# A change to a kernel

A Trainium2 kernel in raw Bass. Each change is traced through the code before it is run; then its result is given, and at the end why.

## The inputs

From the reference program:

~~~python
D_MODEL = 2048
BATCH = 1
SEQ = 256
DEPTH = 1
DEC_BATCH = 8
DEC_SEQ = 4
PAST_LEN = 2048
PAGE_SIZE = 128
N_HEADS = 16
N_KV_HEADS = 4
HEAD_DIM = 64
Q_GROUP = N_HEADS // N_KV_HEADS
ATTN_WIDTH = N_HEADS * HEAD_DIM
KV_WIDTH = N_KV_HEADS * HEAD_DIM
WINDOW = 128
ATTN_BLOCK = 128
ROPE_THETA = 10000.0
POOL_WINDOWS = (2, 4, 8, 16)
N_POOL_GROUPS = 4
POOL_WIDTH = D_MODEL // 2
POOL_GROUP = POOL_WIDTH // N_POOL_GROUPS
POOL_OUT_GROUP = D_MODEL // N_POOL_GROUPS
POOL_HIST = max(POOL_WINDOWS) - 1
IN_WIDTH = ATTN_WIDTH + 2 * KV_WIDTH + POOL_WIDTH + 2 * D_MODEL
PEER_HEADS = 8
N_KEYS = 128
N_EXPERTS = N_KEYS * N_KEYS
D_KEY = 256
HALF_KEY = D_KEY // 2
PEER_TOPK = 16
PEER_CHUNK = 128
ALPHA = (2.0 * DEPTH) ** 0.25
BETA = (8.0 * DEPTH) ** -0.25
LN_EPS = 1e-5
NEG_INF = -1e30
kernel_name = 'hybrid_pool_swa_peer_decode_step'
_drawn_inputs = setup_inputs
def setup_inputs(seed: int = 0) -> dict:
    key = jax.random.key(seed)
    ks = jax.random.split(key, 24)
    f32 = jnp.float32
    buf = min(WINDOW, PAST_LEN)
    nrm = lambda k, shape, scale: jax.random.normal(k, shape, f32) * scale
    return {
        'x_prompt': nrm(ks[0], (BATCH, SEQ, D_MODEL), 1.0),
        'x_sample': nrm(ks[1], (DEC_BATCH, DEC_SEQ, D_MODEL), 1.0),
        'cache_k': nrm(ks[2], (DEC_BATCH, buf, N_KV_HEADS, HEAD_DIM), 1.0),
        'cache_v': nrm(ks[3], (DEC_BATCH, buf, N_KV_HEADS, HEAD_DIM), 1.0),
        'state_pool': nrm(ks[4], (DEC_BATCH, POOL_HIST, POOL_WIDTH), 1.0),
        'w_in': nrm(ks[5], (D_MODEL, IN_WIDTH), D_MODEL ** -0.5),
        'b_in': nrm(ks[6], (IN_WIDTH,), 0.02),
        'attn_sinks': nrm(ks[7], (N_HEADS,), 0.5),
        'w_attn_br': nrm(ks[8], (ATTN_WIDTH, D_MODEL), ATTN_WIDTH ** -0.5),
        'w_pool': nrm(ks[9], (N_POOL_GROUPS, POOL_GROUP, POOL_OUT_GROUP), POOL_GROUP ** -0.5),
        'pool_scale': 1.0 + nrm(ks[10], (N_POOL_GROUPS, POOL_OUT_GROUP), 0.1),
        'w_out': nrm(ks[11], (D_MODEL, D_MODEL), BETA * D_MODEL ** -0.5),
        'ln1_g': 1.0 + nrm(ks[12], (D_MODEL,), 0.02),
        'ln1_b': nrm(ks[13], (D_MODEL,), 0.02),
        'w_query': nrm(ks[14], (D_MODEL, PEER_HEADS * D_KEY), D_MODEL ** -0.5),
        'sub_keys': nrm(ks[15], (PEER_HEADS, 2, N_KEYS, HALF_KEY), HALF_KEY ** -0.5),
        'peer_u': nrm(ks[16], (N_EXPERTS, D_MODEL), D_MODEL ** -0.5),
        'peer_v': nrm(ks[17], (N_EXPERTS, D_MODEL), BETA),
        'ln2_g': 1.0 + nrm(ks[18], (D_MODEL,), 0.02),
        'ln2_b': nrm(ks[19], (D_MODEL,), 0.02),
    }
def setup_inputs(seed=0):
    import zlib
    import numpy as np
    out = dict(_drawn_inputs(seed))
    spreads = {}
    factors = {'b_in': 2.763, 'attn_sinks': 8.0, 'ln2_g': 2.841, 'ln2_b': 2.912}
    for name, (base, spread) in spreads.items():
        noise = np.random.default_rng([zlib.crc32(name.encode()), seed]).standard_normal(out[name].shape)
        drawn = base * np.exp(spread * noise) if base else spread * noise
        out[name] = __import__('jax').numpy.asarray(drawn.astype(out[name].dtype))
    for name, factor in factors.items():
        out[name] = (out[name] * factor).astype(out[name].dtype)
    return out
~~~

## The kernel

This version passes the check below. Parts that the changes do not touch are left out, as marked.

~~~python
from contextlib import ExitStack
import numpy as np
import concourse.bass as bass
from concourse import mybir
F32 = mybir.dt.float32
F32R = mybir.dt.float32r
U32 = mybir.dt.uint32
ALU = mybir.AluOpType
ACT = mybir.ActivationFunctionType
AX_X = mybir.AxisListType.X
P = 128
D = 2048
# ... lines 13 to 15 left out
T = SEQ + NS
# ... lines 17 to 25 left out
ALPHA = 2.0 ** 0.25
EPS = 1e-5
NEG = -1e30
SCALE = HD ** -0.5
KT = D // P
# ... lines 31 to 34 left out
PHASES = {"u": (8, 1), "kv": (4, 1), "q": (8, 1), "gates": (32, 1), "pool": (2, 8), "attn": (8, 2),
          "out": (16, 1), "query": (16, 1), "peer_u": (128, 1), "peer_v": (128, 2)}
UNIT0, OUT0 = {}, {}
_u = _o = 0
for _name, (_n, _k) in PHASES.items():
    UNIT0[_name], OUT0[_name] = _u, _o
# ... lines 41 to 56 stand in the diff
ROT = (0, 1, 3, 4)
KEY_BANK = (2, 5)
TW = T + 8
CONST = {}
_c = 0
for _name, _n in (("ident", 128), ("cos", T), ("sin", T), ("mask", 2 * WIN), ("smask", WIN + NS),
# ... lines 63 to 68 left out
for _name, _n in (("b_in", 52), ("scale", 16), ("sink", 16), ("ssink", 4), ("g1", 16), ("b1", 16),
# ... lines 70 to 96 left out
class Tally:
    def __init__(self, sem):
        self.sem, self.base, self.k = sem, 0, 0
    def inc(self, instruction):
        instruction.then_inc(self.sem, 1)
        self.k += 1
        return self.base + self.k
# ... lines 104 to 109 left out
def layer(nc, xT, w_in, w_pool, w_attn, w_out, w_query, keysT, peer_u, peer_v, vecs, consts,
# ... lines 111 to 113 left out
    with ctx:
        def sb(name, shape, dt=F32):
            return ctx.enter_context(nc.sbuf_tensor(name, shape, dt))
        def sem(name):
            return ctx.enter_context(nc.semaphore(name))
# ... lines 119 to 123 left out
        R = sb("R", [P, KT, T])
        ah = sb("a_hi", [P, KT, T], F32R)
        al = sb("a_lo", [P, KT, T], F32R)
        vec = sb("vec", [P, VECS])
        cst = sb("cst", [P, CONSTS])
        ones = sb("ones", [P, P])
        tiny = sb("tiny", [P, 2])
# ... lines 131 to 152 left out
        GG, o_front = carve(0, 32, T)
# ... lines 154 to 186 left out
        SQ = GG[:, 26:28, :]
        SUMF, SQF, FIRST, VAR, RS0 = (GG[:, n, :] for n in (22, 23, 24, 25, 28))
# ... lines 189 to 205 left out
        MEAN, o = carve(o, T)
# ... lines 207 to 211 left out
        GS, o_ab = carve(o_ab, TOKS, P)
        ps = ctx.enter_context(nc.psum_tensor("ps", [P, 8, 512], F32))
        SB4 = ps[:, 2:6, :]
        TB = ps[:, 6, :]
        OB = ps[:, 7, :]
# ... lines 217 to 222 stand in the diff
            return cst[:, CONST[name][0]:CONST[name][1]]
        def V(name):
            return vec[:, VEC[name][0]:VEC[name][1]]
        loaded = [sem(f"half_loaded_{n}") for n in range(4)]
        hi_ready, lo_ready = sem("hi_ready"), sem("lo_ready")
        outs_done = sem("outs_done")
        ev_act, ev_dve = sem("evicted_by_act"), sem("evicted_by_dve")
# ... lines 230 to 248 left out
        ln_pe, ln_dve, n_aff, n_hi, n_lo = (sem(n) for n in (
            "ln_pe", "ln_dve", "ln_scaled", "h_hi", "h_lo"))
        n_full, y_affine = sem("h_ready"), sem("y_affine_by_dve")
        ln_mean, ln_pcentred = sem("ln_mean"), sem("ln_centred_by_pool")
        ln_centred, ln_var, ln_sqrt, y_normed = (sem(n) for n in (
            "ln_centred", "ln_variance", "ln_sqrt", "y_normed"))
        shifted, squared, sq_added = sem("r_shifted"), sem("r_squared"), sem("square_added")
# ... lines 256 to 270 left out
        def bc(ap, axis, n):
            a = ap.unsqueeze(axis)
            shape = list(a.shape)
            shape[axis] = n
            return a.broadcast_to(shape)
        def block_piece(sp, b, s, n, i=None):
# ... lines 277 to 282 left out
            if n == 0 and i is not None:
                sp.wait_ge(act_ready, 8 * (2 * i + s + 1))
                for m in range(2):
                    sp.wait_ge(a_stored[m], 16 * (2 * i + s + 3) + 1)
            sp.dma_start(dst, src).then_inc(blk_in[s], 16)
        def gate_bank(j, t):
            return ps[:, 2 + 2 * (j % 2) + t // 2, 256 * (t % 2):256 * (t % 2) + 256].rearrange(
                "p (s e) -> p s e", s=2)
        def own_rows(t, odd):
            return t[64 * odd:64 * odd + 64, 8:16, SEQ:T].rearrange("p (a n) t -> p a n t", a=2)
        def own_cols(odd):
            return OB[64 * odd:64 * odd + 64, :].rearrange("p (a g n t) -> p a g n t", a=2, g=2, n=QG)[:, :, odd]
# ... lines 295 to 312 stand in the diff
            def add_square(e):
                ve.wait_ge(squared, KT * n + e + 1)
# ... lines 315 to 322 stand in the diff
            def low(e):
                if n == 0:
                    ve.wait_ge(gr_hi, e + 1)
                    ve.scalar_tensor_tensor(out=bl[:, e, 0:T], in0=R[:, e, :], scalar=V("g1")[:, e:e + 1],
                                            in1=bh[:, e, 0:T].bitcast(F32), op0=ALU.mult, op1=ALU.subtract)\
                        .then_inc(gr_lo, 1)
# ... lines 329 to 335 stand in the diff
            ve.tensor_tensor(FIRST, R[:, 0, :], R[:, 1, :], ALU.add).then_inc(ln_dve, 1)
            for e in range(2, 4):
                take(e)
            ve.wait_ge(ln_pe, 3 * n + 1)
# ... lines 340 to 384 stand in the diff
                else:
                    ve.wait_ge(ln_centred, own_tiles.index(e) + 1)
                ve.tensor_tensor(R[:, e, :], R[:, e, :], RSTD, ALU.mult).then_inc(n_aff, 1)
                if e - 2 >= AFFINE:
                    affine(e - 2)
            for e in range(KT - 2, KT):
                affine(e)
        def norm_pool(pool):
            pool.wait_ge(ln_mean, 2)
# ... lines 394 to 409 stand in the diff
                out = HO[c][r, P * (g // 2):P * (g // 2) + P]
                for kb, pr in enumerate(probs):
                    last = pe.matmul(out, VN[:, kb, g * HD:g * HD + HD], pr[:, g, :],
                                     start=(kb == 0), stop=(kb == len(probs) - 1))
            return last
        @block.sync
        def _(sp):
            def load(src, u0, i, j):
                for h in range(2):
                    sp.wait_ge(lo_ready, 2 * (u0 + j) + h - 3 + i * 4)
                    sp.dma_start(raw[:, j % 2, h * HU:h * HU + HU], src[:, h * HU:h * HU + HU])\
                        .then_inc(loaded[2 * (j % 2) + h], 16)
            def stream(src, u0, n, first=0):
                with sp.Fori(0, n // 2) as i:
                    for j in range(2):
                        load(src[first + 2 * i + j], u0, i, j)
            for q in range(PIECES):
                x, s = slice(2 * q, 2 * q + 2), slice(W8 * q, W8 * q + W8)
                sp.dma_start(R[:, x, :], xT[:, x, :]).then_inc(x_loaded[q], 16)
                for u in range(FIRST_UNITS):
                    sp.dma_start(first_w(u, raw, RAW2)[:, s], w_in[u, :, s]).then_inc(w_loaded[q][u], 16)
            sp.dma_start(vec[:, :], vecs).then_inc(vec_in, 16)
            for u in (4, 5):
                for h in range(2):
                    sp.wait_ge(w0_lo, FIRST_UNITS * (4 * h + 3) + u - 3)
                    sp.dma_start(raw[:, u % 2, h * HU:h * HU + HU], w_in[u, :, h * HU:h * HU + HU])\
                        .then_inc(loaded[2 * (u % 2) + h], 16)
            sp.dma_start(cst[:, :], consts).then_inc(consts_in, 16)
            sp.dma_start(SIN, stT).then_inc(state_in, 16)
            stream(w_in, 6, 18, first=6)
            sp.wait_ge(d_split, PG)
            sp.wait_ge(u_stored, 32)
            sp.wait_ge(q_rope, 2)
            sp.dma_start(KC, kcT).then_inc(caches_in, 16)
            sp.dma_start(VC, vc).then_inc(caches_in, 16)
# ... lines 445 to 448 left out
            sp.wait_ge(h_pv, 2 * QG)
            sp.wait_ge(kv_stored, 32)
            sp.dma_start(R[:, :, :], xT).then_inc(x_again, 16)
            stream(w_out, UNIT0["out"], 8)
            sp.wait_ge(ev_dve, DVE_EV0["attn"] + KT)
            sp.dma_start(SK, keysT).then_inc(keys_in, 16)
            stream(w_out, UNIT0["out"] + 8, 8, first=8)
            stream(w_query, UNIT0["query"], 16)
            stream(peer_u, UNIT0["peer_u"], (BLOCKS - 1) * 8)
            sp.wait_ge(g_stored, 64 * WITH + 65)
            for n in range(2):
                sp.wait_ge(a_stored[n], 33)
            for j in range(8):
                load(peer_u[(BLOCKS - 1) * 8 + j], UNIT0["peer_u"] + (BLOCKS - 1) * 8, 0, j)
                block_piece(sp, j // 4, j // 4, j % 4)
            with sp.Fori(0, BLOCKS // 2 - 1) as i:
                for s in range(2):
                    for j in range(8):
                        load(peer_v[16 * i + 8 * s + j], UNIT0["peer_v"] + 8 * s, 8 * i, j)
                        if j < 4:
                            block_piece(sp, 2 * i + s + 2, s, j, i)
            stream(peer_v, UNIT0["peer_v"] + 112, 16, first=112)
            for e in range(0, KT, 2):
                if e < AFFINE:
                    sp.wait_ge(y_normed, e + 2)
                else:
                    sp.wait_ge(y_affine, e + 2 - AFFINE)
                sp.dma_start(yT[:, e:e + 2, :], R[:, e:e + 2, :]).then_inc(stored, 16)
            sp.wait_ge(stored, 16 * (3 + KT // 2))
        @block.gpsimd
        def _(pool):
            def lower_half(j, h, mark):
                pool.wait_ge(hi_ready, mark)
                s = slice(h * HU, h * HU + HU)
                pool.tensor_tensor(wl[:, j, s], raw[:, j, s], wh[:, j, s].bitcast(F32),
                                   ALU.subtract).then_inc(lo_ready, 1)
# ... lines 485 to 494 left out
        def _(act):
            def hi(phase, i, j):
                units, per = PHASES[phase]
                act.wait_ge(outs_done, OUT0[phase] + (i + j) * per + 1)
                k = (j + 1) % 2
                for h in range(2):
                    act.wait_ge(loaded[2 * k + h], 16 * ((UNIT0[phase] - FIRST_UNITS) // 2 + (j + 1) // 2 + 1) + i * 8)
                    s = slice(h * HU, h * HU + HU)
                    act.activation(wh[:, k, s], raw[:, k, s], ACT.Copy).then_inc(hi_ready, 1)
            def wait_out(phase, n):
                act.wait_ge(outs_done, OUT0[phase] + n + 2)
            def units(phase, n, first, body, step=2):
                with act.Fori(0, n // step) as i:
                    for j in range(step):
                        hi(phase, first + step * i, j)
                        body(first + step * i, j)
# ... lines 511 to 513 left out
            for q in range(PIECES):
                x, s = slice(2 * q, 2 * q + 2), slice(W8 * q, W8 * q + W8)
                act.wait_ge(x_loaded[q], 16)
                act.activation(ah[:, x, :], R[:, x, :], ACT.Copy).then_inc(x_hi, 1)
# ... lines 518 to 524 left out
            def ev_u(i, j, bank=None):
                bank = j if bank is None else bank
                wait_out("u", i + j)
                bias = V("b_in")[:, bass.ds(i + j, 1)]
                act.activation(UP[:, bass.ds(i + j, 1), 16:16 + SEQ], ps[:, bank:bank + 1, 0:SEQ], ACT.Identity,
                               bias=bias)
                act.activation(US[:, bass.ds(i + j, 1), :, 16:20].rearrange("p a b s -> p (a b) s"),
                               ps[:, bank, SEQ:T].rearrange("p (b s) -> p b s", b=DB),
                               ACT.Identity, bias=bias).then_inc(ev_act, 1)
            act.wait_ge(outs_done, 2)
            for h in range(2):
                act.wait_ge(loaded[h], 16)
                s = slice(h * HU, h * HU + HU)
                act.activation(wh[:, 0, s], raw[:, 0, s], ACT.Copy).then_inc(hi_ready, 1)
# ... lines 539 to 541 left out
            act.activation(bh[:, :, T:T + 1], V("g1").unsqueeze(2), ACT.Copy).then_inc(gb_hi, 1)
            act.activation(bh[:, :, T + 1:T + 2], V("b1").unsqueeze(2), ACT.Copy).then_inc(gb_hi, 1)
            act.wait_ge(ev_act, 8)
            act.activation(HOUT.rearrange("p (a s) -> p a s", a=8), UP[:, :, 16 + SEQ - HIST:], ACT.Copy)\
                .then_inc(u_rows, 1)
            act.activation(UOUT.rearrange("p (a s) -> p a s", a=8 * DB),
                           US[:, :, :, 16:20].rearrange("p a b s -> p (a b) s"), ACT.Copy).then_inc(u_rows, 1)
            act.wait_ge(x_lo, 8)
            def ev_kv(i, j):
                wait_out("kv", i + j)
                act.activation(R[:, bass.ds(8 + i + j, 1), :], ps[:, j:j + 1, 0:T], ACT.Identity,
                               bias=V("b_in")[:, bass.ds(8 + i + j, 1)]).then_inc(ev_act, 1)
            def ev_q(i, j):
                wait_out("q", i + j)
                act.activation(R[:, bass.ds(i + j, 1), :], ps[:, j:j + 1, 0:T], ACT.Identity,
                               bias=V("b_in")[:, bass.ds(12 + i + j, 1)]).then_inc(ev_act, 1)
            def ev_gate(i, j):
                wait_out("gates", i + j)
                act.activation(GG[:, bass.ds(i + j, 1), :], ps[:, j % 2:j % 2 + 1, 0:T], ACT.Sigmoid,
                               bias=V("b_in")[:, bass.ds(20 + i + j, 1)]).then_inc(ev_act, 1)
# ... lines 562 to 570 left out
            for j in range(SAMPLE_UNITS):
                if j == 0:
                    act.wait_ge(v_turned, 1)
                    act.wait_ge(d_split, PG)
                    act.activation(VN, TB.rearrange("p (a b) -> p a b", a=2), ACT.Copy).then_inc(v_copied, 1)
                    act.activation(VS[0:NS, :], OB[0:NS, 0:KW], ACT.Copy).then_inc(v_copied, 1)
# ... lines 577 to 584 left out
                if j == 6:
                    act.wait_ge(s_pt, 1)
                    act.activation(CS, TB.rearrange("p (a b) -> p a b", a=4), ACT.Copy).then_inc(s_ptc, 1)
                    act.activation(SM[0:NS, 0:2, :].rearrange("p a b -> p (a b)"),
                                   ps[0:NS, 2, :], ACT.Copy).then_inc(s_ptc, 1)
                hi("gates", 0, j)
                if j == 7:
                    act.wait_ge(s_pv, 1)
                    for odd in range(2):
                        act.activation(own_rows(bh, odd), own_cols(odd), ACT.Copy).then_inc(s_oh, 1)
# ... lines 595 to 599 left out
            with act.Fori(0, QG) as m:
                first = SAMPLE_UNITS + HEAD_UNITS * m
                for j in range(HEAD_UNITS):
# ... lines 603 to 609 left out
                    if j in (3, 4, 5):
# ... lines 611 to 613 left out
                        act.activation(dst, TB.rearrange("p (a b) -> p a b", a=4), ACT.Copy).then_inc(h_ptc, 1)
# ... lines 615 to 619 left out
            act.dma_start(k_shift, k_nat[:, DS:, :]).then_inc(stored, 16)
            act.dma_start(v_shift, vc[DS:, :, :]).then_inc(stored, 16)
            act.dma_start(st_shift, st_nat[:, DS:, :]).then_inc(stored, 16)
            for j in range(2):
                hi("pool", 0, j)
# ... lines 625 to 645 stand in the diff
            ev_query(NHALF - 1)
            def ev_peer(i, j):
                wait_out("peer_u", 8 * i + j)
                if j % 4 == 0:
                    act.wait_ge(a_stored[j // 4], 16 * i + 1)
                act.activation(ST[:, j // 4, j % 4, :], ps[:, j % 2, 0:T], ACT.Gelu).then_inc(ev_act, 1)
            def store_half(i, half):
                act.wait_ge(ev_act, ACT_EV0["peer_u"] + 8 * i + 4 * half + 4)
# ... lines 654 to 680 left out
            with act.Fori(BEFORE + WITH + 1, BLOCKS) as i:
                peer_block(i)
            with act.Fori(0, 60) as i:
                for j in range(2):
                    hi("peer_v", 2 * i, j)
# ... lines 686 to 696 stand in the diff
                               bias=V("b2")[:, e:e + 1]).then_inc(y_normed, 1)
        @block.vector
        def _(ve):
            own = Tally(dve)
            def link(instruction):
                ve.wait_ge(dve, own.inc(instruction))
            for s in (h_prob, h_ol, g_ev):
                ve.sem_inc(s, 1)
            ve.memset(tiny[:, :], 0.0)
            ve.memset(ones[:, :], 1.0 / D).then_inc(ones_set, 1)
            ve.wait_ge(ones_set, 1)
            for q in range(PIECES):
                x, s = slice(2 * q, 2 * q + 2), slice(W8 * q, W8 * q + W8)
                ve.wait_ge(x_hi, q + 1)
                ve.tensor_tensor(al[:, x, :], R[:, x, :], ah[:, x, :].bitcast(F32), ALU.subtract).then_inc(x_lo, 1)
                for u in range(FIRST_UNITS):
                    ve.wait_ge(w0_hi, FIRST_UNITS * q + u + 1)
                    ve.tensor_tensor(first_w(u, wl, WL2)[:, s], first_w(u, raw, RAW2)[:, s],
                                     first_w(u, wh, WH2)[:, s].bitcast(F32), ALU.subtract).then_inc(w0_lo, 1)
# ... lines 716 to 719 left out
            ve.wait_ge(ev_act, 8)
            for n, name in enumerate(("g1", "b1")):
                ve.wait_ge(gb_hi, n + 1)
                ve.tensor_tensor(bl[:, :, T + n:T + n + 1], V(name).unsqueeze(2),
                                 bh[:, :, T + n:T + n + 1].bitcast(F32), ALU.subtract).then_inc(gb_lo, 1)
# ... lines 725 to 727 left out
            for g in range(PG):
# ... lines 729 to 748 left out
                ve.tensor_tensor(bl[:, t, 0:T], PD, bh[:, t, 0:T].bitcast(F32), ALU.subtract).then_inc(d_split, 1)
# ... lines 750 to 753 left out
            def rope(a, b, t0, t1, n, done):
# ... lines 755 to 761 left out
                last.then_inc(done, 1)
            ve.wait_ge(ev_act, 12)
# ... lines 764 to 766 left out
            for n in range(2):
                m = slice(2 * n, 2 * n + 2)
                ve.wait_ge(ev_act, ACT_EV0["q"] + 4 * n + 4)
                rope(qp[:, 0, m], qp[:, 1, m], RT[0][:, m], RT[1][:, m], 2, q_rope)
            def softmax(buf, n, sink, x, shifted):
                link(ve.tensor_reduce(SX[:, 0, x], buf[:, :, 0:n], AX_X, ALU.max))
                link(ve.tensor_tensor(SX[:, 0, x], SX[:, 0, x], sink, ALU.max))
                ve.tensor_tensor(SX[:, 1, x], sink, SX[:, 0, x], ALU.subtract).then_inc(shifted, 1)
                ve.tensor_tensor(buf[:, :, 0:n], buf[:, :, 0:n], bc(SX[:, 0, x], 2, n), ALU.subtract)\
                    .then_inc(shifted, 1)
            def divide(buf, n, x, exped, value, done):
# ... lines 778 to 781 left out
                ve.tensor_tensor(buf[:, :, 0:n], buf[:, :, 0:n], bc(SX[:, 3, x], 2, n), ALU.mult)\
                    .then_inc(done, 1)
# ... lines 784 to 815 left out
            join_halves(QS, lambda r, half: R[r, half:half + 1, :]).then_inc(h_q, 1)
            with ve.Fori(0, QG) as m:
# ... lines 818 to 827 left out
                join_halves(QS, lambda r, half: R[r, bass.ds(2 * m + 2 + half, 1), :]).then_inc(h_q, 1)
                for c, n in ((0, WIN), (1, 2 * WIN)):
                    divide(SM if c == 0 else SP_, n, slice(4 * c, 4 * c + 4), h_exp, 4 * m + 2 * c + 2, h_prob)
                for c in range(2):
                    ve.wait_ge(h_oh, 2 * m + c + 1)
                    ve.tensor_tensor(o_tiles(bl, m, c), HO[c].rearrange("p (a b) -> p a b", a=2),
                                     o_tiles(bh, m, c).bitcast(F32), ALU.subtract).then_inc(h_ol, 1)
                own.stop(QG)
            for o in range(16):
                ve.wait_ge(outs_done, OUT0["pool"] + o + 2)
                ve.scalar_tensor_tensor(out=GG[:, o, :], in0=ps[:, ROT[o % 4], 0:T], scalar=V("scale")[:, o:o + 1],
                                        in1=GG[:, o, :], op0=ALU.mult, op1=ALU.mult).then_inc(ev_dve, 1)
            ve.wait_ge(ev_dve, 16)
            with ve.Fori(0, 4) as i:
                own.start(i, 4 * 3)
                for j in range(4):
                    o = 4 * i + j
                    ve.wait_ge(outs_done, OUT0["attn"] + o + 2)
                    m = ps[:, ROT[j]:ROT[j] + 1, 0:T]
                    link(ve.tensor_tensor(m, m, GG[:, bass.ds(16 + o, 1), :], ALU.mult))
                    link(ve.tensor_tensor(m, m, GG[:, bass.ds(o, 1), :], ALU.add))
                    link(ve.tensor_copy(ah[:, bass.ds(o, 1), :], m))
                    ve.tensor_tensor(al[:, bass.ds(o, 1), :], m, ah[:, bass.ds(o, 1), :].bitcast(F32),
                                     ALU.subtract).then_inc(ev_dve, 1)
                own.stop(4)
            ve.wait_ge(x_again, 16)
            def take_out(e):
                ve.wait_ge(outs_done, OUT0["out"] + e + 2)
# ... lines 856 to 863 stand in the diff
                ve.tensor_copy(SC[:, :, l, :], ps[0:TC, KEY_BANK[l % 2], 0:CH * P].rearrange("p (c n) -> p c n", c=CH))\
                    .then_inc(sc_ev, 1)
            def ev_query(l):
                a = ps[:, ROT[l % 4], :]
                ve.wait_ge(outs_done, OUT0["query"] + l + 2)
                if l >= 2:
                    ve.wait_ge(ev_act, ACT_EV0["query"] + l - 1)
                link(ve.tensor_copy(gb[:, l % 2, :], a[:, T:T + 2]))
                link(ve.scalar_tensor_tensor(out=QT[:, l % 2, :], in0=MEAN, scalar=gb[:, l % 2, 0:1],
                                             in1=a[:, 0:T], op0=ALU.mult, op1=ALU.subtract))
                ve.tensor_tensor(QT[:, l % 2, :], QT[:, l % 2, :], RSTD, ALU.mult).then_inc(q_normed, 1)
            def h_tile(e):
                link(ve.tensor_tensor(R[:, e, :], R[:, e, :], LNP[0], ALU.subtract))
                ve.tensor_tensor(R[:, e, :], R[:, e, :], RSTD, ALU.mult).then_inc(n_aff, 1)
            def h_low(e):
                ve.wait_ge(n_full, e + 2)
                ve.tensor_tensor(al[:, e:e + 2, :], R[:, e:e + 2, :], ah[:, e:e + 2, :].bitcast(F32),
                                 ALU.subtract).then_inc(n_lo, 1)
            for l in range(NHALF):
# ... lines 883 to 892 stand in the diff
            ve.tensor_scalar(R[:, :, :], R[:, :, :], ALPHA, None, ALU.mult).then_inc(y_init, 1)
            ve.wait_ge(sc_ev, NHALF + 2)
            def hold(mark):
                ve.wait_ge(dve, mark)
                ve.tensor_copy(tiny[:, 1:2], tiny[:, 0:1])
            def top16(lists):
                def stage(make):
                    for n, (scores, best, index) in enumerate(lists):
                        for c in range(CH):
                            mark = own.inc(make(scores[:, c], best[:, c], index[:, c]))
# ... lines 903 to 953 left out
            e1, marks = ps[:, 6, :].rearrange("p (t e) -> p t e", t=TOKS), {}
# ... lines 955 to 962 left out
            def one_hots(i, j):
                ve.tensor_tensor(OH[:, j % 2, 0], iotas, spread(I2T, i, j), ALU.is_equal)
                ve.wait_ge(dve, marks["e1"])
# ... lines 966 to 968 left out
            def gate_step(i, j, ahead):
# ... lines 970 to 980 left out
                ve.tensor_tensor(to[:, :, :, TOKS * j:TOKS * j + TOKS].rearrange("p a e t -> p t (a e)"),
                                 both[:, :, 0, :], GS, ALU.add).then_inc(g_ev, 1)
# ... lines 983 to 994 left out
            def gate(s, e):
# ... lines 996 to 999 left out
                ve.tensor_tensor(bl[:, 8 * s + e, 0:T], AB[:, s, e, :], bh[:, 8 * s + e, 0:T].bitcast(F32),
                                 ALU.subtract).then_inc(act_ready, 1)
            def take(o, j, i):
                ve.wait_ge(outs_done, OUT0["peer_v"] + i + o + 2)
                ve.tensor_tensor(R[:, j, :], R[:, j, :], ps[:, ROT[(o + 2) % 4], 0:T], ALU.add).then_inc(ev_dve, 1)
# ... lines 1005 to 1009 left out
            def v_block(i, s):
                ve.wait_ge(blk_in[1 - s], 64 * (i + s + 1))
                ve.wait_ge(outs_done, OUT0["peer_v"] + 32 * i + 16 * s + 1)
                gate(1 - s, 0)
                for u in range(8):
                    if u < 7:
                        gate(1 - s, u + 1)
                    for j in range(2):
                        take(16 * s + 2 * u + j, 2 * u + j, 32 * i)
            with ve.Fori(0, BLOCKS // 2 - 1) as i:
                own.start(i, 32)
                for s in range(2):
                    v_block(i, s)
                own.stop(BLOCKS // 2 - 1)
            v_block(BLOCKS // 2 - 1, 0)
            def take_last(e):
# ... lines 1026 to 1034 stand in the diff
                out = ps[:, bank, 0:cols]
                for n, (t, k) in enumerate(tiles):
                    w = wh[:, slot, t * P:t * P + P]
                    if t % 8 == 0:
                        pe.wait_ge(hi_ready, 2 * u + t // 8 + 1)
# ... lines 1040 to 1043 left out
                for n, (t, k) in enumerate(tiles):
# ... lines 1045 to 1049 left out
            def a_op(t):
                return lambda k: t[:, k, 0:T]
            FULL = [(k, k) for k in range(KT)]
            def unit(phase, evicted, ev0, i, j, mh, ml, m_wait=None):
                pe.wait_ge(evicted, ev0 + i + j - 1)
                product(j % 2, j % 2, FULL, mh, ml, UNIT0[phase] + i + j, m_wait)
            def units(phase, n, first, evicted, ev0, t, step=2):
                with pe.Fori(0, n // step) as i:
                    for j in range(step):
                        unit(phase, evicted, ev0, first + step * i, j, a_op(t[0]), a_op(t[1]))
# ... lines 1060 to 1071 left out
            def first_low(q, u):
                pe.wait_ge(w0_lo, FIRST_UNITS * q + u + 1)
                for k in (2 * q, 2 * q + 1):
                    last = pe.matmul(ps[:, u, 0:T], first_w(u, wl, WL2)[:, k * P:k * P + P], ah[:, k, :],
                                     start=False, stop=(k == KT - 1))
                return last
            for q in range(PIECES - 1):
                for u in range(FIRST_UNITS):
                    first_products(q, u, ah, x_hi)
                    if u:
                        first_products(q, u - 1, al, x_lo)
                first_products(q, FIRST_UNITS - 1, al, x_lo)
                for u in range(FIRST_UNITS):
                    first_low(q, u)
            for u in range(FIRST_UNITS):
                first_products(PIECES - 1, u, ah, x_hi)
                first_products(PIECES - 1, u, al, x_lo)
                first_low(PIECES - 1, u).then_inc(outs_done, 1)
            for n in range(4):
# ... lines 1091 to 1098 stand in the diff
            pe.wait_ge(consts_in, 16)
            for c in range(2):
                for v in range(2):
                    pe.transpose(TB[:, (2 * c + v) * P:(2 * c + v + 1) * P], V2[:, v, c * P:c * P + P], ident)
            for v in range(2):
                last = pe.transpose(OB[0:NS, v * P:v * P + P], V2[:, v, SEQ:T], ident)
            last.then_inc(v_turned, 1)
            for j in range(SAMPLE_UNITS):
                if j == 3:
                    pe.wait_ge(q_side, 1)
                    pe.wait_ge(caches_in, 32)
                    for b in range(DB):
                        out = ps[:, 2, :].rearrange("p (n b i) -> p n b i", n=HEADS, b=DB)[:, :, b, :]
# ... lines 1112 to 1181 left out
            pe.wait_ge(ev_act, ACT_EV0["gates"] + 32)
            for u in range(2):
                for o in range(8):
                    n = 8 * u + o
                    if n >= 4:
                        pe.wait_ge(ev_dve, n - 3)
# ... lines 1188 to 1190 left out
            def pairs(phase, i, j, mh, ml, first=0):
                for o in range(2):
                    pe.wait_ge(ev_dve, DVE_EV0[phase] + 2 * i + 2 * j + o - 3)
# ... lines 1194 to 1198 left out
            def out_unit(i, j, m_wait=None):
                unit("out", ev_dve, DVE_EV0["out"], i, j, a_op(ah), a_op(al), m_wait=m_wait)
            out_unit(0, 0, m_wait=(ev_dve, DVE_EV0["attn"]))
# ... lines 1202 to 1219 left out
            def q_unit(i, j):
                l = 4 * i + j
                pe.wait_ge(ev_act, ACT_EV0["query"] + l - 3)
                product(ROT[j], j % 2, FULL, lambda k: bh[:, k, 0:T + 2], lambda k: bl[:, k, 0:T + 2],
                        UNIT0["query"] + l, cols=T + 2)
            def key_scores(l, j):
                pe.wait_ge(ev_act, ACT_EV0["query"] + l + 1)
# ... lines 1227 to 1229 left out
                for c in range(CH):
                    last = pe.matmul(ps[0:TC, b:b + 1, c * P:c * P + P], QT[:, j, c * TC:c * TC + TC], rhs,
                                     start=True, stop=True)
                last.then_inc(r_pe, 1)
            early, late = range(KT - 2), range(KT - 2, KT)
            pe.wait_ge(gb_lo, 2)
            for j in range(2):
# ... lines 1237 to 1243 stand in the diff
            for j in range(2):
                q_unit(0, 2 + j)
                key_scores(j, j)
            with pe.Fori(1, 4) as i:
                for j in range(4):
                    q_unit(i, j)
# ... lines 1250 to 1259 stand in the diff
                for j in range(8):
                    u_unit(8 * i, j)
            for j in range(8):
                if j == 6:
                    pe.wait_ge(r_idx, 1)
                    for src, dst in ((I1, ps[:, 4, :]), (I2, ps[:, 5, :]), (GA, ps[:, 6, :])):
                        for c in range(CH):
                            last = pe.transpose(dst[:, c * TC:c * TC + TC],
                                                src[:, c].rearrange("p h k -> p (h k)"), ident[0:TC, 0:TC])
                        last.then_inc(r_pe, 1)
                u_unit(8 * (BEFORE - 1), j)
# ... lines 1271 to 1287 left out
            def v_unit(i, s, j):
                if j == 1:
                    pe.wait_ge(ev_act, ACT_EV0["peer_u"] + 128)
                pairs("peer_v", 16 * i + 8 * s, j,
                      lambda k: bh[:, 8 * s + k, 0:T], lambda k: bl[:, 8 * s + k, 0:T], first=2)
            with pe.Fori(0, BLOCKS // 2 - 1) as i:
# ... lines 1294 to 1297 left out
            pe.wait_ge(act_ready, 8 * BLOCKS - 8)
            with pe.Fori(0, 4) as n:
                for j in range(2):
                    pairs("peer_v", 112 + 2 * n, j, a_op(bh), a_op(bl), first=2)
            pe.wait_ge(act_ready, 8 * BLOCKS)
            for j in range(8):
# ... lines 1304 to 1310 stand in the diff
           w_pool, pool_scale, w_out, ln1_g, ln1_b, w_query, sub_keys, peer_u, peer_v, ln2_g, ln2_b):
    import concourse.bacc as bacc
    from concourse.bass_utils import run_bass_kernel_spmd
    r = np.arange(32)
# ... lines 1315 to 1321 left out
    x = np.concatenate([np.asarray(x_prompt).reshape(SEQ, D), np.asarray(x_sample).reshape(NS, D)])
    (cache_k, cache_v, state_pool, w_in, b_in, attn_sinks, w_attn_br, w_pool, pool_scale, w_out, ln1_g, ln1_b,
     w_query, sub_keys, peer_u, peer_v, ln2_g, ln2_b) = (np.asarray(a) for a in (
         cache_k, cache_v, state_pool, w_in, b_in, attn_sinks, w_attn_br, w_pool, pool_scale, w_out, ln1_g,
         ln1_b, w_query, sub_keys, peer_u, peer_v, ln2_g, ln2_b))
    unit = KT * P
# ... lines 1328 to 1332 left out
        np.repeat(attn_sinks.reshape(KVH, QG).T, NS, axis=0),
        ln1_g.reshape(KT, P).T, ln1_b.reshape(KT, P).T, ln2_g.reshape(KT, P).T, ln2_b.reshape(KT, P).T], axis=1)
# ... lines 1335 to 1371 left out
~~~

## The check

Each version is built for the chip and then run in the instruction-level simulator with its race detector on. The run must end, and the outputs must be finite and agree with the reference within bounds. A version can fail by a data race, a semaphore race, a deadlock, NaN or inf, wrong values, a read of memory that it has not written, or a refusal by the build. The simulator fills memory that was never written with NaN and refuses most reads of bytes that still belong to an earlier tile.

## Change 1, to the kernel above

~~~diff
--- before.py
+++ after.py
@@ -41,16 +41,22 @@
     _u += _n
     _o += _n * _k
 UNITS = _u
+BLOCKS = 16
 ACT_EV0 = {"u": 0, "kv": 8, "q": 12, "gates": 20, "query": 52, "peer_u": 68}
 DVE_EV0 = {"pool": 0, "attn": 16, "out": 32, "peer_v": 48}
+NORM_EV0 = DVE_EV0["out"], DVE_EV0["peer_v"] + 16 * (BLOCKS - 1)
 SAMPLE_UNITS = 8
 HEAD_UNITS = (32 - SAMPLE_UNITS) // QG
-POOL_PAIRS = range(1, 8)
-AFFINE = 12
-BLOCKS = 16
+POOL_PAIRS = range(2, 8)
+AFFINE = 13
+TOK3 = T // 3
 BEFORE, WITH = 5, 9
 TOKS = T // (WITH * 8)
 TG = TOKS * 8
+H_FIRST = 2
+def h_pair(l):
+    e = 2 * (l - H_FIRST)
+    return range(e, e + 2) if 0 <= e < D // P else ()
 FIRST_UNITS = 4
 PIECES = 8
 W8 = KT * P // PIECES
@@ -217,6 +223,10 @@
         SUM, SUMSQ = ps[:, 2, 0:T], ps[:, 5, 0:T]
         LNP = (OB[:, 0:T], ps[:, 2, 0:T])
         TMP, RSTD = ps[:, 5, 0:T], TB[:, 0:T]
+        STAT = ps[0:TOK3, 3, 0:3], ps[0:TOK3, 4, 0:3]
+        S3 = GG[0:TOK3, 29, 128:146].rearrange("p (n c) -> p n c", c=3)
+        RP, RP1 = ps[0:TOK3, 4, 3:6], ps[0:TOK3, 4, 6:9]
+        ONE, DIAG = GG[0:TOK3, 29, 0:P], GG[0:TOK3, 30, :].rearrange("p (c t) -> p c t", c=3)
         HO = (OB[:, 0:256], OB[:, 256:512])
         ident = cst[:, CONST["ident"][0]:CONST["ident"][1]]
         def C(name):
@@ -295,18 +305,28 @@
         def o_tiles(t, m, c):
             return t[:, 8:16, c * P:c * P + P].rearrange("p (a b) t -> p a b t", a=2)[
                 :, :, bass.ds(m, 1), :].rearrange("p a b t -> p a (b t)")
-        def norm_first(ve, own, link, n, done, take):
+        def tile_shifted(engine, n, e):
+            if e < 4:
+                engine.wait_ge(shifted, 4 * n + e + 1)
+            else:
+                engine.wait_ge(ev_dve, NORM_EV0[n] + e + 1)
+        def norm_first(ve, own, link, n, take, scale):
+            marks, done = {}, NORM_EV0[n]
             def centre(e):
                 ve.wait_ge(ev_dve, done + e + 1)
                 ve.scalar_tensor_tensor(out=R[:, e, :], in0=TB[:, 0:T], scalar=-float(KT // 2), in1=R[:, e, :],
                                         op0=ALU.mult, op1=ALU.add).then_inc(shifted, 1)
+            def centre_ahead(e):
+                marks[e] = own.inc(ve.scalar_tensor_tensor(
+                    out=R[:, e, :], in0=TB[:, 0:T], scalar=-float(KT // 2) / scale, in1=R[:, e, :],
+                    op0=ALU.mult, op1=ALU.add))
             def add_sum(e):
-                ve.wait_ge(shifted, KT * n + e + 1)
+                tile_shifted(ve, n, e)
                 if e == 0:
                     marks["sum"] = own.inc(ve.tensor_copy(SUM, R[:, e, :]))
                     return
                 ve.wait_ge(dve, marks["sum"])
-                if e < KT - 1:
+                if e < KT - 2:
                     marks["sum"] = own.inc(ve.tensor_tensor(SUM, SUM, R[:, e, :], ALU.add))
                 else:
                     ve.tensor_tensor(SUMF, SUM, R[:, e, :], ALU.add).then_inc(ln_dve, 1)
@@ -315,8 +335,8 @@
                 if e == 0:
                     ve.tensor_copy(SUMSQ, SQ[:, 0]).then_inc(sq_added, 1)
                     return
-                ve.wait_ge(sq_added, (KT - 1) * n + e)
-                if e < KT - 1:
+                ve.wait_ge(sq_added, (KT - 2) * n + e)
+                if e < KT - 2:
                     ve.tensor_tensor(SUMSQ, SUMSQ, SQ[:, e % 2], ALU.add).then_inc(sq_added, 1)
                 else:
                     ve.tensor_tensor(SQF, SUMSQ, SQ[:, e % 2], ALU.add).then_inc(ln_dve, 1)
@@ -329,7 +349,6 @@
             def finish(e):
                 add_sum(e)
                 add_square(e)
-            marks = {}
             for e in range(2):
                 take(e)
             ve.wait_ge(ev_dve, done + 2)
@@ -340,45 +359,64 @@
             for e in range(4):
                 centre(e)
             for e in range(4, KT):
+                if e > 6:
+                    finish(e - 1)
+                centre_ahead(e)
+                ve.wait_ge(dve, marks[e])
                 take(e)
-                centre(e)
-                for f in {4: (0, 1), 5: (2, 3)}.get(e, (e - 2,)):
+                for f in {4: (0, 1), 5: (2, 3), 6: (4, 5)}.get(e, ()):
                     finish(f)
+                for f in {4: (0, 1), 5: (2, 3), 6: (4, 5)}.get(e, (e - 1,)):
                     low(f)
-            for e in range(KT - 2, KT):
-                finish(e)
-            for e in range(KT - 2, KT):
-                low(e)
+            low(KT - 1)
         def norm_tile(act, n, e):
-            act.wait_ge(shifted, KT * n + e + 1)
+            tile_shifted(act, n, e)
             if e >= 2:
-                act.wait_ge(sq_added, (KT - 1) * n + e - 1)
+                act.wait_ge(sq_added, (KT - 2) * n + e - 1)
             act.activation(SQ[:, e % 2], R[:, e, :], ACT.Square).then_inc(squared, 1)
             if n == 0:
                 act.activation(bh[:, e, 0:T], R[:, e, :], ACT.Copy, scale=V("g1")[:, e:e + 1]).then_inc(gr_hi, 1)
-        def norm_stats(ve, link, n):
-            ve.wait_ge(ln_pe, 3 * n + 2)
+        def norm_stats(ve, link):
+            ve.wait_ge(ln_pe, 2)
             ve.tensor_copy(MEAN, LNP[0]).then_inc(ln_mean, 1)
-            ve.wait_ge(ln_mean, n + 1)
+            ve.wait_ge(ln_mean, 1)
             link(ve.tensor_tensor(VAR, LNP[0], MEAN, ALU.mult))
-            ve.wait_ge(ln_pe, 3 * n + 3)
+            ve.wait_ge(ln_pe, 3)
             ve.scalar_tensor_tensor(out=TMP, in0=LNP[1], scalar=EPS, in1=VAR, op0=ALU.add, op1=ALU.subtract)\
                 .then_inc(ln_var, 1)
-            ve.wait_ge(ln_sqrt, n + 1)
+            ve.wait_ge(ln_sqrt, 1)
             link(ve.reciprocal(RSTD, VAR))
             link(ve.tensor_copy(RS0, RSTD))
             link(ve.tensor_tensor(VAR, RSTD, RS0, ALU.mult))
             link(ve.scalar_tensor_tensor(out=VAR, in0=TMP, scalar=-0.5, in1=VAR, op0=ALU.mult, op1=ALU.mult))
             link(ve.scalar_tensor_tensor(out=RSTD, in0=VAR, scalar=1.5, in1=RSTD, op0=ALU.add, op1=ALU.mult))
-        def norm_last(ve):
+        def norm_last(ve, link):
             by_pool = [2 * p + j for p in POOL_PAIRS for j in range(2)]
             own_tiles = [e for e in range(KT) if e not in by_pool]
             def affine(e):
                 ve.wait_ge(n_aff, KT + e + 1)
                 ve.tensor_scalar(R[:, e, :], R[:, e, :], V("g2")[:, e:e + 1], V("b2")[:, e:e + 1],
                                  ALU.mult, ALU.add).then_inc(y_affine, 1)
-            for e in own_tiles:
+            def centre(e):
                 ve.tensor_tensor(R[:, e, :], R[:, e, :], LNP[0], ALU.subtract).then_inc(ln_centred, 1)
+            mean, var, dev, w = (S3[:, n] for n in range(4))
+            ve.wait_ge(ln_pe, 3 + 2)
+            link(ve.tensor_copy(mean, STAT[0]))
+            link(ve.tensor_tensor(w, STAT[0], mean, ALU.mult))
+            ve.wait_ge(ln_mean, 2)
+            centre(own_tiles[0])
+            ve.wait_ge(ln_pe, 3 + 3)
+            ve.scalar_tensor_tensor(out=var, in0=STAT[1], scalar=EPS, in1=w, op0=ALU.add, op1=ALU.subtract)\
+                .then_inc(ln_var, 1)
+            ve.wait_ge(ln_sqrt, 2)
+            link(ve.reciprocal(RP, dev))
+            link(ve.tensor_tensor(w, RP, var, ALU.mult))
+            link(ve.scalar_tensor_tensor(out=w, in0=RP, scalar=-0.5, in1=w, op0=ALU.mult, op1=ALU.mult))
+            link(ve.scalar_tensor_tensor(out=RP1, in0=w, scalar=1.5, in1=RP, op0=ALU.add, op1=ALU.mult))
+            ve.tensor_tensor(DIAG, bc(ident[0:TOK3, 0:TOK3], 1, 3), bc(RP1, 2, TOK3), ALU.mult).then_inc(ln_dve, 1)
+            for e in own_tiles[1:]:
+                centre(e)
+            ve.wait_ge(ln_pe, 3 + 4)
             for e in range(KT):
                 if e in by_pool:
                     ve.wait_ge(ln_pcentred, by_pool.index(e) // 2 + 1)
@@ -394,16 +432,40 @@
             for p in POOL_PAIRS:
                 r = R[:, 2 * p:2 * p + 2, :]
                 pool.tensor_tensor(r, r, bc(MEAN, 1, 2), ALU.subtract).then_inc(ln_pcentred, 1)
-        def norm_act(act, n):
-            act.wait_ge(ln_var, n + 1)
+        def norm_act(act):
+            act.wait_ge(ln_var, 1)
             act.activation(VAR, TMP, ACT.Sqrt).then_inc(ln_sqrt, 1)
         def norm_c(pe, n):
             pe.wait_ge(ln_dve, 3 * n + 1)
             pe.matmul(TB[:, 0:T], ones[:, :], FIRST, start=True, stop=True).then_inc(ln_pe, 1)
-        def norm_sums(pe, n):
-            for k, total in enumerate((SUMF, SQF)):
-                pe.wait_ge(ln_dve, 3 * n + 2 + k)
-                pe.matmul(LNP[k], ones[:, :], total, start=True, stop=True).then_inc(ln_pe, 1)
+        def norm_sums(pe):
+            pe.wait_ge(ln_dve, 2)
+            pe.matmul(LNP[0], ones[:, :], SUMF, start=True, stop=False)
+            tile_shifted(pe, 0, KT - 1)
+            pe.matmul(LNP[0], ones[:, :], R[:, KT - 1, :], start=False, stop=True).then_inc(ln_pe, 1)
+            pe.wait_ge(ln_dve, 3)
+            pe.matmul(LNP[1], ones[:, :], SQF, start=True, stop=False)
+            pe.wait_ge(squared, KT)
+            pe.matmul(LNP[1], ones[:, :], SQ[:, (KT - 1) % 2], start=False, stop=True).then_inc(ln_pe, 1)
+        def last_sums(pe):
+            def columns(k, a, start):
+                for c in range(3):
+                    last = pe.matmul(STAT[k][:, c:c + 1], a[:, c * TOK3:c * TOK3 + TOK3],
+                                     ones[:, 0:1], start=(start and c == 0), stop=(not start and c == 2))
+                return last
+            sums = SUMF, SQF
+            last = R[:, KT - 1, :], SQ[:, (KT - 1) % 2]
+            pe.wait_ge(ln_dve, 3 + 3)
+            pe.matmul(LNP[0], ones[:, :], SUMF, start=True, stop=False)
+            for k in range(2):
+                columns(k, sums[k], True)
+            tile_shifted(pe, 1, KT - 1)
+            pe.matmul(LNP[0], ones[:, :], last[0], start=False, stop=True)
+            columns(0, last[0], False).then_inc(ln_pe, 1)
+            pe.wait_ge(squared, 2 * KT)
+            columns(1, last[1], False).then_inc(ln_pe, 1)
+            pe.wait_ge(ln_dve, 3 + 4)
+            pe.matmul(RSTD, ONE, DIAG.rearrange("p c t -> p (c t)"), start=True, stop=True).then_inc(ln_pe, 1)
         def values(pe, c, probs):
             for g in range(KVH):
                 r = slice(64 * (g % 2), 64 * (g % 2) + 64)
@@ -625,21 +687,21 @@
             units("attn", 8, 0, lambda i, j: None)
             for l in range(KT):
                 hi("out", l - l % 2, l % 2)
-                for e in {4: (0, 1), 5: (2, 3)}.get(l, (l - 2,) if l > 5 else ()):
+                for e in {4: (0, 1), 5: (2, 3), 6: (4, 5)}.get(l, (l - 1,) if l > 6 else ()):
                     norm_tile(act, 0, e)
-            norm_tile(act, 0, KT - 2)
             hi("query", 0, 0)
             norm_tile(act, 0, KT - 1)
-            norm_act(act, 0)
+            norm_act(act)
             def ev_query(l):
                 act.wait_ge(q_normed, l + 1)
                 act.activation(QT[:, l % 2, :], QT[:, l % 2, :], ACT.Identity, scale=-1.0,
                                bias=gb[:, l % 2, 1:2]).then_inc(ev_act, 1)
-                g, b = V("g1")[:, l:l + 1], V("b1")[:, l:l + 1]
-                act.wait_ge(n_aff, l + 1)
-                act.activation(ah[:, l, :], R[:, l, :], ACT.Identity, scale=g, bias=b).then_inc(n_hi, 1)
-                act.wait_ge(n_hi, l + 1)
-                act.activation(R[:, l, :], R[:, l, :], ACT.Identity, scale=g, bias=b).then_inc(n_full, 1)
+                for e in h_pair(l):
+                    g, b = V("g1")[:, e:e + 1], V("b1")[:, e:e + 1]
+                    act.wait_ge(n_aff, e + 1)
+                    act.activation(ah[:, e, :], R[:, e, :], ACT.Identity, scale=g, bias=b).then_inc(n_hi, 1)
+                    act.wait_ge(n_hi, e + 1)
+                    act.activation(R[:, e, :], R[:, e, :], ACT.Identity, scale=g, bias=b).then_inc(n_full, 1)
             for l in range(1, NHALF):
                 hi("query", l - l % 2, l % 2)
                 ev_query(l - 1)
@@ -686,11 +748,15 @@
             for u in range(8):
                 if u < 7:
                     hi("peer_v", 120 + u - u % 2, u % 2)
-                for e in range(max(2 * u - 4, 0), max(2 * u - 2, 0)):
+                for e in {2: range(5)}.get(u, (2 * u - 1, 2 * u) if u > 2 else ()):
                     norm_tile(act, 1, e)
-            for e in range(KT - 4, KT):
-                norm_tile(act, 1, e)
-            norm_act(act, 1)
+                if u == 6:
+                    act.activation(tiny[:, 1:2], tiny[:, 0:1], ACT.Sqrt)
+            norm_tile(act, 1, KT - 1)
+            act.wait_ge(ln_pe, 3 + 2)
+            act.activation(MEAN, LNP[0], ACT.Copy).then_inc(ln_mean, 1)
+            act.wait_ge(ln_var, 2)
+            act.activation(S3[:, 2], S3[:, 1], ACT.Sqrt).then_inc(ln_sqrt, 1)
             for e in range(AFFINE):
                 act.wait_ge(n_aff, KT + e + 1)
                 act.activation(R[:, e, :], R[:, e, :], ACT.Identity, scale=V("g2")[:, e:e + 1],
@@ -856,8 +922,8 @@
                 ve.scalar_tensor_tensor(out=R[:, e, :], in0=R[:, e, :], scalar=ALPHA, in1=ps[:, e % 2, 0:T],
                                         op0=ALU.mult, op1=ALU.add).then_inc(ev_dve, 1)
             ve.wait_ge(ev_dve, DVE_EV0["attn"] + KT)
-            norm_first(ve, own, link, 0, DVE_EV0["out"], take_out)
-            norm_stats(ve, link, 0)
+            norm_first(ve, own, link, 0, take_out, ALPHA)
+            norm_stats(ve, link)
             ve.sem_inc(sc_ev, 2)
             def key_scores_copy(l):
                 ve.wait_ge(r_pe, l + 1)
@@ -883,10 +949,10 @@
                 if l >= 2:
                     key_scores_copy(l - 2)
                 ev_query(l)
-                h_tile(l)
-                if l % 2 and l > 1:
-                    h_low(l - 3)
-            h_low(KT - 2)
+                for e in h_pair(l):
+                    h_tile(e)
+                for e in h_pair(l - 1)[0:1]:
+                    h_low(e)
             for l in range(NHALF - 2, NHALF):
                 key_scores_copy(l)
             ve.wait_ge(n_lo, KT // 2)
@@ -1026,9 +1092,9 @@
                 ve.wait_ge(outs_done, OUT0["peer_v"] + 16 * (BLOCKS - 1) + e + 2)
                 ve.tensor_tensor(R[:, e, :], R[:, e, :], ps[:, ROT[(e + 2) % 4], 0:T], ALU.add).then_inc(ev_dve, 1)
             ve.wait_ge(act_ready, 8 * BLOCKS)
-            norm_first(ve, own, link, 1, DVE_EV0["peer_v"] + 16 * (BLOCKS - 1), take_last)
-            norm_stats(ve, link, 1)
-            norm_last(ve)
+            link(ve.memset(ONE, 1.0))
+            norm_first(ve, own, link, 1, take_last, 1.0)
+            norm_last(ve, link)
         @block.tensor
         def _(pe):
             def product(bank, slot, tiles, mh, ml, u, m_wait=None, cols=T):
@@ -1091,8 +1157,7 @@
                 if n >= 2:
                     pe.wait_ge(ev_act, n + 3)
                 product(FIRST_UNITS + n % 2, n % 2, FULL, a_op(ah), a_op(al), UNIT0["u"] + FIRST_UNITS + n)
-            units("kv", 4, 0, ev_act, ACT_EV0["kv"], x)
-            units("q", 8, 0, ev_act, ACT_EV0["q"], x)
+            units("kv", 12, 0, ev_act, ACT_EV0["kv"], x)
             def gate_unit(first, j):
                 unit("gates", ev_act, ACT_EV0["gates"], first, j, a_op(ah), a_op(al))
             pe.wait_ge(ev_act, 12)
@@ -1237,7 +1302,7 @@
                 pe.wait_ge(ev_dve, DVE_EV0["out"] + KT - 1 + j)
                 first_queries(j, early)
                 if j == 0:
-                    norm_sums(pe, 0)
+                    norm_sums(pe)
             for j in range(2):
                 first_queries(j, late).then_inc(outs_done, 1)
             pe.wait_ge(keys_in, 16)
@@ -1250,10 +1315,10 @@
                     key_scores(4 * i + j - 2, j % 2)
             pe.wait_ge(n_hi, KT)
             pe.wait_ge(n_lo, KT // 2)
-            def u_unit(i, j):
-                unit("peer_u", ev_act, ACT_EV0["peer_u"], i, j, a_op(ah), a_op(al))
+            def u_unit(i, j, back=0):
+                unit("peer_u", ev_act, ACT_EV0["peer_u"] - back, i, j, a_op(ah), a_op(al))
             for j in range(8):
-                u_unit(0, j)
+                u_unit(0, j, back=2 if j < 2 else 0)
                 if j < 2:
                     key_scores(NHALF - 2 + j, j)
             with pe.Fori(1, BEFORE - 1) as i:
@@ -1304,7 +1369,7 @@
                 v_unit(BLOCKS // 2 - 1, 1, j)
                 if j == 1:
                     norm_c(pe, 1)
-            norm_sums(pe, 1)
+            last_sums(pe)
 def _axes(a, shape, order):
     return np.ascontiguousarray(a.reshape(shape).transpose(order))
 def kernel(x_prompt, x_sample, cache_k, cache_v, state_pool, w_in, b_in, attn_sinks, w_attn_br,
~~~

### Trace

1. Hunks in order.
- Constants: `NORM_EV0` is new, `POOL_PAIRS` becomes `range(2, 8)`, `AFFINE` 12 → 13, `TOK3` = 288 // 3 = 96, and `h_pair` is new.
- Aliases: `STAT` (banks 3 and 4), `S3`, `ONE`, `DIAG` (GG rows 29 and 30), `RP`/`RP1` (bank 4).
- `norm_first`: `tile_shifted`, `centre_ahead`, totals stop at tile 14, new loop order.
- `norm_tile`, `norm_stats`, `norm_last`, `norm_act`: new counts; the second norm uses per-token statistics.
- `norm_sums`, and new `last_sums`: the PE adds tile 15.
- ACT: tile order, `h_pair` in `ev_query`, a dummy Sqrt on `tiny`, `MEAN` copied by ACT.
- DVE: `h_pair` calls, `memset(ONE)`. PE: kv and q merged into 12 units, `u_unit` with `back`.
- The `@block.sync` code appears in no hunk.

2. `shifted` and `ev_dve`. `centre(e)` increments `shifted` for e = 0..3 only, so 4 per norm; `tile_shifted` waits `4 * n + e + 1`, giving 1..4 and 5..8. For e ≥ 4 it waits `NORM_EV0[n] + e + 1`, with bases 32 and 48 + 240 = 288, which is the increment of the take of tile e. Is R[e] already shifted then? `centre_ahead(e)` adds -8/scale times TB, and `ve.wait_ge(dve, marks[e])` precedes `take(e)`; the take then multiplies by ALPHA in norm 0 and by 1 in norm 1. Both give -8·TB, so the value matches.

3. Does `centre_ahead(4)` in norm 1 read R[4] before block 14's take has finished? Before it, `centre(3)` waits `ev_dve` ≥ 292, beyond every increment of the earlier block. It reads TB after `ve.wait_ge(ln_pe, 3 * n + 1)`, printed in the unchanged loop head. Closed.

4. `sq_added` and `squared`. Increments come at e = 0 and e = 1..13: 14 per norm, equal to KT - 2. `add_square(14)` waits 14n + 14 and writes SQF. ACT at e = 15 waits 14n + 14, so tile 13's use of `SQ[:, 1]` is over. PE then reads `SQ[:, 1]` after `squared` 16 or 32. The counts balance.

5. `ln_dve` and `ln_pe`. Norm 0: FIRST 1, SUMF 2, SQF 3. Norm 1: FIRST 4, SUMF 5, SQF 6, DIAG 7. `last_sums` waits 6 before using both totals, then 7 before the RSTD matmul. `ln_pe` goes 1, 2, 3, then 4 (`norm_c`), 5, 6, 7; DVE waits 5, 6, 7 and ACT waits 5. Every target is reached.

6. Banks. Are banks 3 and 4 still being read by takes when STAT is written? `ROT[(e + 2) % 4]` gives bank 3 for e = 12 and bank 4 for e = 13. `finish(14)` follows `take(14)`, and `add_sum(13)` waited for the take of tile 13, so `ln_dve` 6 covers both. Tiles 14 and 15 use banks 0 and 1. LNP[0] is bank 7, while the next PE writes go to bank 4. RP is written only after `ln_pe` 6, when the PE is finished with bank 4.

7. STAT accumulation. The first column starts its bank and columns 1 and 2 do not. The Trainium skill's PSUM page says a start clears the bits of the whole bank over the quadrants written, and a later matmul overwrites where a bit is clear. Partitions 0..95 are quadrants 0..2, so the first pass overwrites and tile 15 accumulates. Result: three mean columns, and three mean-square columns, since `ones` holds 1/D.

8. Operands. Each new DVE instruction has one PSUM tensor input: STAT[0] with `mean`, STAT[1] with `w`, RP with `var` or `w`, RP1 with `ident`. ONE is [96, 128] and DIAG [96, 288], giving 128 × 288 of RP1[t, c]: RSTD replicated. ONE is written by `link(ve.memset(ONE, 1.0))` before use. Whether other carves share GG rows 29 and 30 is in left-out lines; nothing is inferred.

9. `ln_mean`, `ln_var`, `ln_sqrt` each reach 2: ACT's `MEAN` copy is the second `ln_mean`, after `ln_pe` 5, itself far after DVE's first. Legal and ordered.

10. Query phase. `h_pair(l)` covers l = 2..9, tiles 0..15. At l = 3, `h_low(0)` waits `n_full` 2, supplied by ACT's `ev_query(2)`, which needs only DVE's iteration 2. At l = 10, `h_low(14)` waits 16, supplied by `ev_query(9)`. `n_lo` reaches 8. No cycle.

11. `u_unit(0, j, back=2)` waits `ev_act` ≥ 65 and 66, meaning query tiles 12 and 13, the last users of banks 0 and 1. The merged kv/q call keeps consecutive units and evictions. These hold.

12. The tail of `norm_last`. Pool has tiles 4..15 in six pairs; DVE has 0..3. `n_aff` runs to KT + 16. In the loop, `if e - 2 >= AFFINE` is true only for e = 15, giving `affine(13)`, followed by `affine(14)` and `affine(15)`: `y_affine` ends at 3. ACT runs `for e in range(AFFINE)`, tiles 0..12, so `y_normed` ends at 13.

13. Who waits on them? The sync queue has `for e in range(0, KT, 2):`, `if e < AFFINE:`, `sp.wait_ge(y_normed, e + 2)`, else `sp.wait_ge(y_affine, e + 2 - AFFINE)`. At e = 0 it waits 2; at e = 10 it waits 12, both met. At e = 12, 12 < 13 is true, so it waits `y_normed` ≥ 14. Tile 13 was normed by DVE, which increments `y_affine`. With AFFINE = 12 the same test sent e = 12 to `y_affine` ≥ 2, where 12 increments of `y_normed` sufficed; an odd boundary splits the pair (12, 13).

14. Could anything raise `y_normed` to 14? The only printed increment is ACT's in the AFFINE loop. An unseen extra one would have let the passing version's e = 10 wait be met by 11 tiles, so none is suggested. The SP queue halts there, never storing tiles 12..15 or reaching the `stored` wait.

15. Weighing: the checked counts of steps 2–11 close on printed lines. The SP wait for 14 against 13 increments is certain on every schedule. The forecast is a hang at the output stores of the last norm.

Verdict before the run: it deadlocks (chance of passing: 3 in 100).

### Result

The version deadlocked.

~~~text
DeadlockException: Deadlock detected!
simulate(): machine quiescent with 5 timeline(s) still parked — deadlock:
  The program has branches, so an instruction said to be still to come may never run.
  Core 0: SP is stuck at I-920 (DMACopy, kernel.py:538): y_normed (Sem199) is 13 and must be >= 14. Everything found on this core that adds to it has run; ACT I-2618 (Activation, kernel.py:762) is the last in program order.
  Core 0: PE is stuck at I-12328 (EventSemaphore, just after kernel.py:468): barrier_Pool_Activation_PE_DVE_SP_release (Sem97) is 0 and must be >= 1. PL I-12335 (EventSemaphore) would add 4, but comes 1 instruction after I-12334, where PL is stuck.
  Core 0: DVE is stuck at I-12330 (EventSemaphore, just after kernel.py:398): barrier_Pool_Activation_PE_DVE_SP_release (Sem97) is 0 and must be >= 1. PL I-12335 (EventSemaphore) would add 4, but comes 1 instruction after I-12334, where PL is stuck.
  Core 0: PL is stuck at I-12334 (EventSemaphore, just after kernel.py:434): barrier_Pool_Activation_PE_DVE_SP_gather (Sem96) is 3 and must be >= 4. SP I-12331 (Drain, just after kernel.py:538) would add 1, but comes 3 instructions after I-920, where SP is stuck.
  Core 0: ACT is stuck at I-12326 (EventSemaphore, just after kernel.py:762): barrier_Pool_Activation_PE_DVE_SP_release (Sem97) is 0 and must be >= 1. PL I-12335 (EventSemaphore) would add 4, but comes 1 instruction after I-12334, where PL is stuck.
~~~

## Trying a fix

Step 13 found this fault, and step 12 has its counts. SP I-920 is the store of pair (12, 13); `y_normed` (Sem199) is 13 and must be >= 14. The other four timelines stand at the closing barrier. A repair must wait on both counters for the split pair, keeping `AFFINE = 13`.

~~~diff
--- before.py
+++ after.py
@@ -533,6 +533,6 @@
             for e in range(0, KT, 2):
                 if e < AFFINE:
-                    sp.wait_ge(y_normed, e + 2)
-                else:
+                    sp.wait_ge(y_normed, min(e + 2, AFFINE))
+                if e + 2 > AFFINE:
                     sp.wait_ge(y_affine, e + 2 - AFFINE)
                 sp.dma_start(yT[:, e:e + 2, :], R[:, e:e + 2, :]).then_inc(stored, 16)
~~~

Pairs 0 to 10 keep their waits. The pair at 12 waits for `y_normed` 13 and `y_affine` 1, and the pair at 14 for `y_affine` 3, which covers tiles 13 to 15 in DVE order. All targets are reached, so the eight stores complete and `stored` can reach 176. The remaining risk is wrong values from the new statistics, which the deadlock left uncompared. The other engines had finished their work without a reported race, so a pass is likely. Chance of passing: 90 in 100.

The patched version passed the check.

The run confirms that every wait is met and that the outputs agree with the reference; the patched version was not run on a chip. The patch cures the fault: the store at e = 12 waits for ACT's tile 12 and DVE's tile 13, and no store waits for more than its own two tiles need. It keeps `AFFINE = 13` and gives up nothing of the change. The printed code shows no other place to mend.

## Why change 1 failed

The deciding rule is arithmetic in the code: a wait must not ask for more than the increments that exist. With `AFFINE` = 12 the boundary was even, so each stored pair belonged to one engine and the two-way test was enough. A chip would be harmed too: the Trainium skill's page on debugging hangs names unsatisfiable semaphore waits as a cause of hangs (not run on a chip).

The trace in hindsight. The forecast was right. Steps 12 and 13 decided it, and both hold.

Step 8 is false in "Each new DVE instruction has one PSUM tensor input": `ve.memset(ONE, 1.0)` and `ve.reciprocal(RP, dev)` have none; at most one is true. Step 10 is false in "needs only DVE's iteration 2": ACT runs `hi("query", l - l % 2, l % 2)` before `ev_query(2)`, and that also waits on `loaded` and `outs_done`. Neither touches the finding.

The message settles step 14's doubt: everything found that adds to `y_normed` had run. Step 8 left the sharing of the GG rows to left-out lines. The patched version keeps everything else of the change and passed, so no second fault showed in its run.

To carry over. When a constant that divides tiles between two engines changes, evaluate every consumer's wait at the boundary tile. A loop that steps by two needs waits that cover both engines' tiles where an odd boundary splits its pair.
